# A change to a kernel

A Trainium2 kernel in Tile. Each change is traced through the code before it is run; then its result is given, and at the end why.

## The inputs

From the reference program:

~~~python
D_MODEL = 2048
BATCH = 1
SEQ = 256
DEPTH = 2
GRID_W = 64
CTX_LEN = 256
N_MIXERS = 2
EPS = 1e-6
RWKV_HEAD = 64
RWKV_HEADS = D_MODEL // RWKV_HEAD
RWKV_LORA = max(32, int(round(1.8 * D_MODEL ** 0.5 / 32)) * 32)
RWKV_GN_EPS = 64e-5
N_SHIFT_TARGETS = 6
RET_HEADS = 8
RET_QK_HEAD = D_MODEL // RET_HEADS
RET_V_DIM = 2 * D_MODEL
RET_V_HEAD = RET_V_DIM // RET_HEADS
RET_IN_DIM = 2 * D_MODEL + 2 * RET_V_DIM
RET_CHUNK = 64
ROPE_BASE = 10000.0
N_RWKV_LAYERS = (DEPTH + N_MIXERS - 1) // N_MIXERS
N_RET_LAYERS = DEPTH // N_MIXERS
kernel_name = "hybrid_rwkv7_retention_dit_trunk"
F32 = jnp.float32
_first_inputs = setup_inputs
~~~

The reference program's inputs, by name, type and shape:

~~~text
x: float32 [1, 256, 2048]
c: float32 [1, 2048]
ctx: float32 [1, 256, 2048]
c_ctx: float32 [2048]
ada_w: float32 [2, 2048, 6144]
ada_b: float32 [2, 6144]
norm_g: float32 [2, 2048]
rk_mix: float32 [1, 6, 2048]
rk_w_in: float32 [1, 4, 2048, 2048]
rk_w0: float32 [1, 2, 2048]
rk_w1: float32 [1, 2, 2048, 96]
rk_w2: float32 [1, 2, 96, 2048]
rk_a0: float32 [1, 2, 2048]
rk_a1: float32 [1, 2, 2048, 96]
rk_a2: float32 [1, 2, 96, 2048]
rk_k_k: float32 [1, 2048]
rk_k_a: float32 [1, 2048]
rk_r_k: float32 [1, 32, 64]
rk_ln_g: float32 [1, 2048]
rk_ln_b: float32 [1, 2048]
rk_w_out: float32 [1, 2048, 2048]
rt_w_in: float32 [1, 2048, 12288]
rt_decay_logit: float32 [1, 2, 8]
rt_gn_g: float32 [1, 4096]
rt_w_out: float32 [1, 4096, 2048]
final_g: float32 [2048]
~~~

## The kernel

This version passes the check below. Parts that the changes do not touch are left out, as marked.

~~~python
import math
from contextlib import ExitStack
import numpy as np
import concourse.bass as bass
import concourse.tile as tile
from concourse import mybir
F32 = mybir.dt.float32
F32R = mybir.dt.float32r
BF16 = mybir.dt.bfloat16
AF = mybir.ActivationFunctionType
ALU = mybir.AluOpType
PSUM = bass.MemoryType.PSUM
DRAM = bass.MemoryType.DRAM
D = 2048
KD = D // 128
T = 512
TL = 256
LORA = 96
CDEC = math.exp(-0.5)
GN_EPS = 64e-5
EPS = 1e-6
def shape_constants():
    f = np.float32
    c = {}
    c["ident"] = np.eye(128, dtype=f)
    m = np.ones((128, T), f)
    m[:, ::64] = 0
    c["cmask"] = m
# ... lines 29 to 31 left out
    c["ind2"] = ind
    bc = np.zeros((128, 4, 128), f)
    for q in range(4):
        bc[32 * q, q, :64] = -1
        bc[32 * q + 1, q, 64:] = -1
    c["bcsel"] = bc
# ... lines 38 to 42 left out
    msk = np.zeros((128, 2, 2, 128), f)
    ii = np.arange(64)[:, None]
    tt = np.arange(64)[None, :]
    for d in range(2):
# ... lines 47 to 50 left out
        for p in range(2):
            hb, hk = (1 - p) * 64, p * 64
            ck, cr = (1 - p) * 64, p * 64
            msk[hb:hb + 64, d, p, ck:ck + 64] = -1.0 * bk_
            msk[hb:hb + 64, d, p, cr:cr + 64] = br_
            msk[hk:hk + 64, d, p, ck:ck + 64] = kk_
            msk[hk:hk + 64, d, p, cr:cr + 64] = kr_
    c["msk"] = msk
    nf = 64
    inv = (10000.0 ** (-np.arange(nf, dtype=f) / f(nf))).astype(f)
    t = np.arange(TL)
    row = (t // 64).astype(f)
    col = (t % 64).astype(f)
    ang = np.concatenate([row[:, None] * inv, col[:, None] * inv], axis=-1).astype(f)
    c["cos"] = np.ascontiguousarray(np.cos(ang).T.astype(f))
    c["sin"] = np.ascontiguousarray(np.sin(ang).T.astype(f))
    n = np.arange(256)[None, None, :]
    mm = (np.arange(128)[:, None, None] + 128 * np.arange(2)[None, :, None])
    dist = np.zeros((128, 4, 2, 256), f)
    dist[:, 0] = np.maximum(n - mm, 0)
    dist[:, 1] = np.maximum(mm - n, 0)
    dist[:, 2] = n + 256 - mm
    dist[:, 3] = 256 - n + mm
    c["dist"] = dist
# ... lines 75 to 80 stand in the diff
        self.dbg = dbg or {}
        self.inv_eng = self.nc.gpsimd
    def dump(self, name, src, dst_sl=None):
        if name in self.dbg:
            d = self.dbg[name]
            self.nc.sync.dma_start(d if dst_sl is None else d[dst_sl], src)
    def setup(self, es):
        nc, tc, a = self.nc, self.tc, self.a
        self.dr = es.enter_context(tc.tile_pool(name="dr", bufs=1, space=DRAM))
        self.ps = es.enter_context(tc.tile_pool(name="ps", bufs=4, space=PSUM))
        self.cp = cp = es.enter_context(tc.tile_pool(name="cp", bufs=1))
        self.wr = es.enter_context(tc.tile_pool(name="wr", bufs=1))
        def const(name, shape, dt=F32):
            t = cp.tile(shape, F32, name="c_" + name, tag="c_" + name)
            nc.sync.dma_start(t, a[name])
            return t
        self.ident = const("ident", [128, 128])
        self.ind2 = const("ind2", [128, 32])
        self.selc = const("selc", [128, 2])
        self.vc = cp.tile([128, 4, 128], F32, name="vc")
        rows = [
            [("norm_g", 32), ("ada_b", 96)],
            [("rk_mix", 96), ("rk_w0", 32)],
            [("rk_a0", 32), ("rk_k_k", 16), ("rk_k_a", 16), ("rk_r_k", 16), ("rk_ln_g", 16),
# ... lines 105 to 108 left out
        with tc.tile_pool(name="vr", bufs=1) as vr:
            for b in (2, 3, 0, 1):
                n = sum(x[1] for x in rows[b])
                rt = vr.tile([128, 128], F32, name=f"rt{b}", tag=f"rt{b}")
                o = 0
                for name, k in rows[b]:
                    nc.sync.dma_start(rt[o:o + k, :], a[name].rearrange("(r c) -> r c", c=128))
                    self.col[name] = (b, o)
                    o += k
                pt = self.psum("c")
                nc.tensor.transpose(pt[:, :n], rt[:n, :], self.ident[:n, :n])
                nc.vector.tensor_copy(self.vc[:, b, :n], pt[:, :n])
        self.cst = cp.tile([128, KD, 32], F32, name="cst")
        nc.gpsimd.memset(self.cst, 0.0)
        sg = cp.tile([128, 2, KD], F32, name="sgc")
        for i, name in enumerate(("c", "c_ctx")):
            src = self.colv(name, 0, KD)
            nc.scalar.activation(sg[:, i, :], src, AF.Sigmoid)
            nc.vector.tensor_tensor(self.cst[:, :, i], src, sg[:, i, :], ALU.mult)
# ... lines 128 to 131 left out
        self.gs = cp.tile([128, 2, KD, 2], F32, name="gs")
    def colv(self, name, i, n=1):
        b, o = self.col[name]
        return self.vc[:, b, o + i:o + i + n]
    def psum(self, tag, name=None):
        bufs = {"acc": 4, "b": 2, "c": 2}[tag]
        return self.ps.tile([128, 512], F32, name=name or ("ps_" + tag), tag="ps_" + tag, bufs=bufs)
    def wraw(self):
        return self.wr.tile([128, 4, 512], F32, name="wraw", tag="wraw", bufs=2)
    def ada_block(self, i, b, pool=None):
        nc = self.nc
        pt = self.psum("b")
        for kq in range(4):
            w = self.wraw() if pool is None else pool.tile([128, 4, 512], F32, name="wada", tag="wada", bufs=4)
            nc.sync.dma_start(
                w, self.a["ada_w"][i, kq * 512:(kq + 1) * 512, b * 512:(b + 1) * 512]
                .rearrange("(k p) n -> p k n", p=128))
            for g in range(4):
                nc.tensor.matmul(pt[32 * g:32 * g + 32, :], self.cst[:, kq * 4 + g, :], w[:, g, :],
                                 start=(kq == 0), stop=(kq == 3))
        s = self.cp.tile([128, 512], F32, name="adas", tag="adas", bufs=1)
        nc.scalar.copy(s, pt)
        pc = self.psum("c")
# ... lines 155 to 157 left out
        bias = self.colv("ada_b", i * 48 + b * 4, 4)
        nc.vector.tensor_tensor(
            self.adac[:, i, b * 4:b * 4 + 4, :], pc[:, 0:8].rearrange("p (t j) -> p t j", j=2),
            bias.unsqueeze(2).broadcast_to([128, 4, 2]), ALU.add)
        if 4 <= b < 8:
            t0 = (b - 4) * 4
            nc.vector.scalar_tensor_tensor(
                self.gs[:, i, t0:t0 + 4, :], self.adac[:, i, b * 4:b * 4 + 4, :], 1.0,
                self.colv("norm_g", i * KD + t0, 4).unsqueeze(2).broadcast_to([128, 4, 2]),
                ALU.add, ALU.mult)
# ... lines 168 to 171 left out
    def split(self, hi, lo, src):
        self.nc.scalar.copy(hi, src)
        self.nc.vector.tensor_tensor(lo, src, hi.bitcast(F32), ALU.subtract)
    def wsplit(self, src):
        hi = self.wp.tile([128, 2, 512], F32R, name="whi", tag="whi", bufs=self.wb)
        lo = self.wp.tile([128, 2, 512], F32R, name="wlo", tag="wlo", bufs=self.wb)
        self.split(hi, lo, src)
        return hi, lo
    def gemm(self, *args, **kw):
        for _ in self.gemm_steps(*args, **kw):
            pass
    def gemm_steps(self, wsrc, xop, outs, nk=KD, ncol=512):
        nc = self.nc
        for kq in range(nk // 4):
            w = self.wraw()
            nc.sync.dma_start(w[:, :, :ncol], wsrc(kq).rearrange("(k p) n -> p k n", p=128))
            for k2 in range(2):
                hi = self.wp.tile([128, 2, 512], F32R, name="whi", tag="whi", bufs=self.wb)
                lo = self.wp.tile([128, 2, 512], F32R, name="wlo", tag="wlo", bufs=self.wb)
                self.split(hi[:, :, :ncol], lo[:, :, :ncol], w[:, 2 * k2:2 * k2 + 2, :ncol])
                for kk in range(2):
                    d = kq * 4 + k2 * 2 + kk
                    for pt, kind, sl, xs in outs:
                        for n, (x_, w_) in enumerate(((0, hi), (1, hi), (0, lo))):
                            st, sp = d == 0 and n == 0, d == nk - 1 and n == 2
                            xa = xop(d)[:, x_, xs]
                            wa = w_[:, kk, sl]
                            if kind == "w":
                                nc.tensor.matmul(pt, wa, xa, start=st, stop=sp)
# ... lines 201 to 203 left out
    def load_tokens(self, es):
        nc, tc = self.nc, self.tc
        self.xT = self.dr.tile([KD, 128, T], F32, name="xT")
        with tc.tile_pool(name="tok", bufs=1) as tp:
            xt = tp.tile([128, 4, D], F32, name="xt")
            ss = tp.tile([128, 4], F32, name="ssx")
            for m in range(4):
                src = self.a["x"] if m < 2 else self.a["ctx"]
# ... lines 212 to 216 left out
            for m in range(4):
                xn = tp.tile([128, D], F32, name="xn", tag="xn", bufs=2)
                nc.vector.tensor_scalar(xn, xt[:, m, :], ss[:, m:m + 1], None, ALU.mult)
                for dq in range(4):
                    pt = self.psum("acc")
# ... lines 222 to 226 left out
            for d in range(KD):
                pt = self.psum("acc")
                for m in range(4):
                    nc.tensor.transpose(pt[:, m * 128:(m + 1) * 128], xt[:, m, d * 128:(d + 1) * 128], self.ident)
                st = tp.tile([128, T], F32, name="xts", tag="xts", bufs=2)
                nc.scalar.copy(st, pt)
                nc.sync.dma_start(self.xT[d], st)
    def modulate(self, q):
        nc = self.nc
        for d in range(4 * q, 4 * q + 4):
            for j in range(2):
                hs = self.h[:, d, j * TL:(j + 1) * TL]
                nc.scalar.activation(hs, hs, AF.Identity, scale=self.gs[:, 0, d, j:j + 1], bias=self.shift(0, d, j))
    def ev(self):
        return self.xs.tile([128, T], F32, name="ev", tag="ev", bufs=4)
    def xop_tile(self):
        return self.xp.tile([128, 2, T], F32R, name="xop", tag="xop", bufs=16)
    def mix(self, j, d):
        nc = self.nc
        t = self.xs.tile([128, T], F32, name="xm", tag="xm", bufs=2)
        h = self.h[:, d, :]
        mx = self.colv("rk_mix", j * KD + d)
        nc.scalar.activation(t, h, AF.Copy, scale=self.omix[:, j * KD + d:j * KD + d + 1])
# ... lines 250 to 259 left out
        ctx = (t[:, TL + 1:], h[:, TL:T - 1]) if d < 8 else (t[:, TL:T - 1], h[:, TL + 1:])
        for o, hs in (lat, ctx):
            nc.vector.scalar_tensor_tensor(o, hs, mx, o, ALU.mult, ALU.add)
        x = self.xop_tile()
        self.split(x[:, 0, :], x[:, 1, :], t)
        return x
    def layer0_proj(self, es):
        nc, tc = self.nc, self.tc
        a = self.a
        full = slice(0, T)
        xs = [None] * KD
        xop = lambda d: xs[d]
        self.rT = self.dr.tile([KD, 128, T], F32, name="rT")
        self.gT = self.dr.tile([KD, 128, T], F32, name="gT")
        self.vD = self.dr.tile([KD, 128, 4, 128], F32, name="vD")
        self.vcD = self.dr.tile([KD, 128, 4, 128], F32, name="vcD")
        self.omix = self.xs.tile([128, 96], F32, name="omix")
        nc.vector.tensor_scalar(self.omix, self.colv("rk_mix", 0, 96), -1.0, 1.0, ALU.mult, ALU.add)
        def wcols(j, eg):
            return lambda kq: a["rk_w_in"][j, kq * 512:(kq + 1) * 512, eg * 512:(eg + 1) * 512]
        wa = ExitStack()
        wap = wa.enter_context(tc.tile_pool(name="wap", bufs=1))
        for eg in range(4):
            acc = [self.psum("acc") for _ in range(4)]
            steps = self.gemm_steps(wcols(0, eg), xop,
                                    [(acc[i], "w", slice(128 * i, 128 * i + 128), full) for i in range(4)])
            for q in range(4):
                if eg == 0:
# ... lines 288 to 293 left out
            for _ in steps:
                pass
            if eg == 0:
                wa.close()
            for i in range(4):
                st = self.ev()
                nc.scalar.copy(st, acc[i])
                nc.sync.dma_start(self.rT[4 * eg + i], st)
        self.lo1 = self.lop.tile([LORA, 4, T], F32, name="lo1")
        for which, j, wn in ((0, 4, "rk_w1"), (1, 5, "rk_a1")):
            for d in range(KD):
                xs[d] = self.mix(j, d)
            acc = [self.psum("acc") for _ in range(2)]
            w1 = a[wn]
            for kq in range(4):
                w = self.wraw()
                for n in range(2):
                    nc.sync.dma_start(w[:, :, n * 96:(n + 1) * 96],
                                      w1[n, kq * 512:(kq + 1) * 512, :].rearrange("(k p) n -> p k n", p=128))
                for k2 in range(2):
                    hi = self.wp.tile([128, 2, 512], F32R, name="whi", tag="whi", bufs=self.wb)
                    lo = self.wp.tile([128, 2, 512], F32R, name="wlo", tag="wlo", bufs=self.wb)
                    self.split(hi[:, :, :192], lo[:, :, :192], w[:, 2 * k2:2 * k2 + 2, :192])
                    for kk in range(2):
                        d = kq * 4 + k2 * 2 + kk
                        for n in range(2):
                            for m, (x_, w_) in enumerate(((0, hi), (1, hi), (0, lo))):
                                nc.tensor.matmul(acc[n][:LORA, :], w_[:, kk, n * 96:(n + 1) * 96], xs[d][:, x_, :],
                                                 start=(d == 0 and m == 0), stop=(d == KD - 1 and m == 2))
            for n in range(2):
                nc.scalar.activation(self.lo1[:, which * 2 + n, :], acc[n][:LORA, :], AF.Copy if which else AF.Tanh)
        for d in range(KD):
            xs[d] = self.mix(2, d)
        for eg in range(4):
            acc = [self.psum("acc") for _ in range(4)]
            self.gemm(wcols(2, eg), xop, [(acc[m], "x", slice(0, 512), slice(128 * m, 128 * m + 128)) for m in range(4)])
            for m in range(4):
                st = self.ev()
                nc.scalar.copy(st, acc[m])
                nc.sync.dma_start(self.vD[4 * eg:4 * eg + 4, :, m, :].rearrange("e p c -> p e c"),
                                  st.rearrange("p (e c) -> p e c", c=128))
                av = acc[m].rearrange("p (h v) -> p h v", v=64)
                mu = self.xs.tile([128, 8], F32, name="vmu", tag="vmu", bufs=2)
                nc.vector.tensor_reduce(mu, av, mybir.AxisListType.X, ALU.add)
                nc.vector.tensor_scalar(mu, mu, 1.0 / 64, None, ALU.mult)
                sc = self.ev()
                nc.vector.tensor_tensor(sc.rearrange("p (h v) -> p h v", v=64), av,
                                        mu.unsqueeze(2).broadcast_to([128, 8, 64]), ALU.subtract)
                nc.sync.dma_start(self.vcD[4 * eg:4 * eg + 4, :, m, :].rearrange("e p c -> p e c"),
                                  sc.rearrange("p (e c) -> p e c", c=128))
            self.ada_block(0, 8 + eg)
        for d in range(KD):
            xs[d] = self.mix(3, d)
        for eg in range(4):
            acc = [self.psum("acc") for _ in range(4)]
            self.gemm(wcols(3, eg), xop, [(acc[i], "w", slice(128 * i, 128 * i + 128), full) for i in range(4)])
            for i in range(4):
                st = self.ev()
                nc.scalar.activation(st, acc[i], AF.Sigmoid)
                s2 = self.ev()
                nc.vector.tensor_tensor(s2, acc[i], st, ALU.mult)
                nc.sync.dma_start(self.gT[4 * eg + i], s2)
        for d in range(KD):
            xs[d] = self.mix(1, d)
        self.kx = list(xs)
    def layer0_k(self):
        nc, tc, a = self.nc, self.tc, self.a
        full = slice(0, T)
        self.krD = self.dr.tile([KD, 2, 128, 1024], F32, name="krD")
        self.btD = self.dr.tile([KD, 2, 128, 1024], F32, name="btD")
# ... lines 364 to 499 stand in the diff
        self.Td = self.dr.tile([8, 2, 2, 2, 2, 8, 32, 32], F32, name="Td")
        self.T1d = self.dr.tile([8, 2, 2, 2, 8, 32, 32], F32, name="T1d")
        order = [[0, 1, 2, 3], [3, 2, 1, 0]]
        seq = [[4 + c for c in order[d]] + [c for c in order[d]] for d in range(2)]
        x1 = self.x1
        with tc.tile_pool(name="sp", bufs=1) as sp:
            st = {}
            ones = sp.tile([128, 32], F32, name="ones32")
            nc.vector.memset(ones, 1.0)
            def inverse(g):
                L = sp.tile([128, 32, 32], F32, name="invL", tag="invL")
                nc.sync.dma_start(L, self.Ld[g].rearrange("b e d p u i t -> (b e d p u) i t"))
                X = sp.tile([128, 32, 32], F32, name="invX", tag="invX")
                tmp = sp.tile([128, 32, 32], F32, name="invT", tag="invT")
                nc.gpsimd.memset(X, 0.0)
                nc.gpsimd.memset(X.rearrange("p a b -> p (a b)")[:, ::33], 1.0)
                for t in range(1, 32):
                    lrow = L[:, 0:t, t].unsqueeze(1).broadcast_to([128, t, t])
                    self.inv_eng.tensor_tensor(tmp[:, 0:t, 0:t], X[:, 0:t, 0:t], lrow, ALU.mult)
                    nc.vector.tensor_reduce(X[:, 0:t, t], tmp[:, 0:t, 0:t], mybir.AxisListType.X, ALU.add)
                nc.sync.dma_start(self.Td[g].rearrange("b e d p u i t -> (b e d p u) i t"), X)
                Y = sp.tile([128, 32, 32], F32, name="invT", tag="invT")[0:64]
                nc.vector.tensor_copy(Y, X[0:64].rearrange("p j t -> p t j"))
                nc.sync.dma_start(self.T1d[g].rearrange("e d p u i t -> (e d p u) i t"), Y)
            def loads(e):
                S = st[e] = {"uv": [], "kr": [], "bt": [], "in": [], "tt": []}
                for d in range(2):
                    it = sp.tile([128, 2, 4, 2, 128], F32, name="it", tag="it", bufs=4)
                    nc.sync.dma_start(it.rearrange("p a b c d -> p (a b c d)"), self.itD[e, d])
                    S["in"].append(it)
                    kr = sp.tile([128, 4, 2, 128], F32, name="kr", tag="kr", bufs=3)
                    nc.sync.dma_start(kr.rearrange("p a b c -> p (a b c)"), self.krD[e, d])
                    S["kr"].append(kr)
                    bt = sp.tile([128, 2, 4, 128], F32, name="bt", tag="bt", bufs=3)
                    nc.sync.dma_start(bt.rearrange("p a b c -> p (a b c)"), self.btD[e, d])
                    S["bt"].append(bt)
                    w = sp.tile([128, 2, 4, 128], F32, name="uv", tag="uv", bufs=3)
                    for p in range(2):
                        ps_ = slice(64 * p, 64 * p + 64)
                        nc.sync.dma_start(w[ps_, p, :, :], self.vcD[e, ps_])
                    S["uv"].append(w)
            def tinv(e):
                S = st[e]
                for d in range(2):
                    tt = sp.tile([128, 8, 64], F32, name="tt", tag="tt", bufs=4)
                    t1 = sp.tile([128, 8, 32], F32, name="t1", tag="t1", bufs=2)
                    S["tt"].append(tt)
                    xs = sp.tile([128, 8, 32], F32, name="x21", tag="x21", bufs=1)
                    px = self.psum("c")
                    it = S["in"][d]
                    for p in range(2):
                        hb = 64 * (1 - p)
                        for blk in range(2):
                            r0 = hb + 32 * blk
                            nc.sync.dma_start(tt[r0:r0 + 32, :, 32 * blk:32 * blk + 32],
                                              self.Td[e // 2, blk, e % 2, d, p].rearrange("u i t -> i u t"))
                        nc.gpsimd.memset(tt[hb + 32:hb + 64, :, 0:32], 0.0)
                        nc.sync.dma_start(t1[hb:hb + 32], self.T1d[e // 2, e % 2, d, p].rearrange("u i t -> i u t"))
                    for u in range(8):
                        for p in range(2):
                            hb = 64 * (1 - p)
                            nc.tensor.matmul(px[hb + 32:hb + 64, 32 * u:32 * u + 32],
                                             it[hb:hb + 32, p, u // 2, u % 2, hb + 32:hb + 64], t1[hb:hb + 32, u, :],
                                             start=True, stop=True)
                    for p in range(2):
                        hb = 64 * (1 - p)
                        r = slice(hb + 32, hb + 64)
                        nc.scalar.copy(xs[r], px[r, 0:256].rearrange("p (u c) -> p u c", c=32))
                    py = self.psum("c")
                    for u in range(8):
                        for p in range(2):
                            hb = 64 * (1 - p)
                            nc.tensor.matmul(py[hb:hb + 32, 32 * u:32 * u + 32], xs[hb + 32:hb + 64, u, :],
                                             tt[hb + 32:hb + 64, u, 32:64], start=True, stop=True)
                    for p in range(2):
                        hb = 64 * (1 - p)
                        r = slice(hb, hb + 32)
                        nc.scalar.copy(tt[r, :, 32:64], py[r, 0:256].rearrange("p (u c) -> p u c", c=32))
# ... lines 578 to 583 left out
            def scan(e):
                S = st[e]
                uv = S["uv"]
                S["o"] = o = sp.tile([128, 4, 128], F32, name="o", tag="o", bufs=2)
                for s in range(8):
# ... lines 589 to 592 left out
                    B = [slice(64 * (1 - p), 64 * (1 - p) + 64) for m, p in mp]
                    V = [slice(64 * p, 64 * p + 64) for m, p in mp]
                    zs = [None, None]
                    for d in range(2):
                        m, p = mp[d]
                        zo[d] = self.psum("acc")
                        if s > 0:
                            nc.tensor.matmul(zo[d][:, 0:128], S["kr"][d][:, m, p, :], sbd[d, s % 2], start=True, stop=False)
                        for h in range(2):
                            nc.tensor.matmul(zo[d][B[d], 64 * h:64 * h + 64], S["in"][d][V[d], p, m, h, B[d]],
# ... lines 603 to 605 left out
                        nc.scalar.activation(zs[d][B[d], :], zo[d][B[d], 0:128], AF.Copy, scale=-1.0)
                    for d in range(2):
                        m, p = mp[d]
                        us[d] = self.psum("acc")
                        for h in range(2):
                            nc.tensor.matmul(us[d][B[d], 64 * h:64 * h + 64], S["tt"][d][B[d], 2 * m + h, :],
                                             zs[d][B[d], 64 * h:64 * h + 64], start=True, stop=True)
                        nc.scalar.copy(uv[d][B[d], p, m, :], us[d][B[d], 0:128])
# ... lines 614 to 621 left out
                                nc.tensor.matmul(us[d][64 * h:64 * h + 64, 256:320], S["bt"][d][:, p, m, 64 * h:64 * h + 64],
                                                 uv[d][:, p, m, 64 * h:64 * h + 64], start=True, stop=True)
# ... lines 624 to 640 left out
            def back(e):
                S = st.pop(e)
                o = S["o"]
                og = o.rearrange("p m (h v) -> p (m h) v", v=64)
                bc = lambda z: z.unsqueeze(2).broadcast_to([128, 8, 64])
# ... lines 646 to 661 left out
                bt = sp.tile([128, T], F32, name="gsq", tag="gsq", bufs=2)
                nc.scalar.activation(bt, pv, AF.Identity, bias=self.colv("rk_ln_b", e))
                pt = self.psum("c")
# ... lines 665 to 670 left out
            def out_chunk(j, eg):
# ... lines 672 to 682 left out
                for k2 in range(2):
                    hi, lo = self.wsplit(w[:, 2 * k2:2 * k2 + 2, :])
                    wh.append(hi)
                    wl.append(lo)
                for i in range(4):
                    e = 4 * eg + i
                    pt = self.psum("b")
# ... lines 690 to 725 left out
    def layer1_in(self):
# ... lines 727 to 729 left out
        with tc.tile_pool(name="op", bufs=1) as op:
# ... lines 731 to 734 left out
            pb = self.psum("c")
# ... lines 736 to 739 left out
            for d in range(KD):
                xn = op.tile([128, T], F32, name="xn1", tag="xn1", bufs=2)
                nc.vector.tensor_tensor(xn, x1[:, d, :], rs, ALU.mult)
                for j in range(2):
                    sl = slice(TL * j, TL * j + TL)
                    nc.scalar.activation(xn[:, sl], xn[:, sl], AF.Identity, scale=self.gs[:, 1, d, j:j + 1],
                                         bias=self.shift(1, d, j))
# ... lines 747 to 749 left out
    def retention(self):
# ... lines 751 to 753 left out
        with tc.tile_pool(name="rp", bufs=1) as rp:
# ... lines 755 to 784 left out
            for h in range(8):
# ... lines 786 to 792 left out
                t1 = rp.tile([128, 2, TL], F32, name="dt1", tag="dt1")
# ... lines 794 to 796 left out
                acc = [self.psum("acc") for _ in range(4)]
                lat, full = slice(0, TL), slice(0, T)
                self.gemm_qk(h, acc)
                qr = rp.tile([128, 2, TL], F32, name="qr", tag="qr", bufs=1)
                kr = rp.tile([128, 2, T], F32, name="krt", tag="krt", bufs=1)
                for dst, p0, p1 in ((qr, acc[0], acc[1]), (kr, acc[2], acc[3])):
                    ta = rp.tile([128, TL], F32, name="ra", tag="ra", bufs=2)
                    tb = rp.tile([128, TL], F32, name="rb", tag="rb", bufs=2)
# ... lines 805 to 808 left out
                    tb = rp.tile([128, TL], F32, name="rb", tag="rb", bufs=2)
# ... lines 810 to 814 left out
                acc = [self.psum("acc") for _ in range(4)]
# ... lines 816 to 820 left out
                at = rp.tile([128, 4, TL], F32, name="at", tag="at", bufs=1)
                for m in range(4):
                    pt = self.psum("b")
# ... lines 824 to 827 left out
                acc = [self.psum("acc") for _ in range(2)]
# ... lines 829 to 849 left out
                for k in range(4):
                    pt = self.psum("b")
# ... lines 852 to 856 left out
    def gemm_qk(self, h, acc):
        nc, a = self.nc, self.a
        for kq in range(4):
# ... lines 860 to 864 left out
            for k2 in range(2):
                hi, lo = self.wsplit(w[:, 2 * k2:2 * k2 + 2, :])
# ... lines 867 to 874 left out
    def final(self):
        nc, tc, a = self.nc, self.tc, self.a
        with tc.tile_pool(name="fp", bufs=1) as fp:
# ... lines 878 to 883 left out
            for q in range(4):
                pt = self.psum("c")
# ... lines 886 to 890 left out
            for q in range(4):
                xl = fp.tile([128, 4, TL], F32, name="xl", tag="xl", bufs=2)
                nc.sync.dma_start(xl, self.x1D[4 * q:4 * q + 4].rearrange("e p t -> p e t"))
                for m in range(2):
                    pt = self.psum("c")
# ... lines 896 to 906 left out
            for cg in range(4):
                acc = [self.psum("acc") for _ in range(2)]
# ... lines 909 to 927 left out
    def build(self):
        tc, nc = self.tc, self.nc
        with ExitStack() as es:
            self.setup(es)
            self.ec = self.cp.tile([128, KD, 2, 8], F32, name="ec")
            self.sb = self.cp.tile([128, KD, 8], F32, name="sb")
# ... lines 934 to 938 left out
            with tc.tile_pool(name="wp", bufs=1) as self.wp, tc.tile_pool(name="lop", bufs=1) as self.lop, \
                    tc.tile_pool(name="xp", bufs=1) as self.xp:
# ... lines 941 to 947 left out
            with tc.tile_pool(name="wp1", bufs=1) as self.wp:
# ... lines 949 to 951 left out
            with tc.tile_pool(name="xp2", bufs=1) as self.xp:
# ... lines 953 to 988 left out
~~~

## The check

Each version is built for the chip and then run in the instruction-level simulator with its race detector on. The run must end, and the outputs must be finite and agree with the reference within bounds. A version can fail by a data race, a semaphore race, a deadlock, NaN or inf, wrong values, a read of memory that it has not written, or a refusal by the build. The simulator fills memory that was never written with NaN and refuses most reads of bytes that still belong to an earlier tile. Tile gives a tile its slot at its first write; tiles of one tag take their slots in the order in which the code first writes them, while other ready work may be reordered; a deadlock over slots is found when the kernel is built.

## Change 1, to the kernel above

~~~diff
--- before.py
+++ after.py
@@ -75,6 +75,29 @@
     c["ones"] = np.ones((128, 128), f)
     return c
 CONSTS = shape_constants()
+class Wheel:
+    def __init__(self, k):
+        self.k, self.ev, self.last = k, [], {}
+    def at(self, t, fn):
+        self.ev.append((t, len(self.ev), fn))
+    def run(self):
+        tc, nc = self.k.tc, self.k.nc
+        for _, _, fn in sorted(self.ev, key=lambda x: x[:2]):
+            ins = nc.cur_bb.bb.instructions
+            n0 = len(ins)
+            fn()
+            ins = nc.cur_bb.bb.instructions
+            for i in ins[n0:]:
+                e = i.engine
+                if e not in PINNED:
+                    continue
+                if e in self.last:
+                    tc.add_manual_dep(i, self.last[e], mybir.DependencyInfo(
+                        mybir.DependencyClass.NoSync, mybir.DependencyReason.DATA), reason="line")
+                self.last[e] = i.name
+        self.ev = []
+PINNED = (mybir.EngineType.PE, mybir.EngineType.DVE, mybir.EngineType.Activation)
+KT1 = 47.0
 class K:
     def __init__(self, tc, a, dbg=None):
         self.tc, self.nc, self.a = tc, tc.nc, a
@@ -364,136 +387,249 @@
         self.itD = self.dr.tile([KD, 2, 128, 2048], F32, name="itD")
         self.Ld = self.dr.tile([8, 2, 2, 2, 2, 8, 32, 32], F32, name="Ld")
         with tc.tile_pool(name="kp", bufs=1) as kp:
-            def g():
-                return kp.tile([128, T], F32, name="g", tag="g", bufs=18)
+            def g(tag, bufs):
+                return kp.tile([128, T], F32, name=tag, tag=tag, bufs=bufs)
             cmask = kp.tile([128, T], BF16, name="cmask")
-            cm = g()
+            cm = g("em", 2)
             nc.sync.dma_start(cm, a["cmask"])
             nc.vector.tensor_copy(cmask, cm)
             msk = kp.tile([128, 2, 2, 128], BF16, name="msk")
-            mf = g()
+            mf = g("em", 2)
             nc.sync.dma_start(mf, a["msk"].rearrange("p a b c -> p (a b c)"))
             nc.vector.tensor_copy(msk.rearrange("p a b c -> p (a b c)"), mf)
-            bcf = g().rearrange("p (q c) -> p q c", q=4)
-            nc.sync.dma_start(bcf, a["bcsel"])
-            bcs = kp.tile([128, 4, 128], F32R, name="bcs")
-            nc.scalar.copy(bcs, bcf)
             rki = kp.tile([128, KD, 2], F32, name="rki")
             for h in range(2):
                 nc.vector.tensor_scalar(rki[:, :, h], self.colv("rk_r_k", 0, KD), self.ind2[:, h:h + 1], None, ALU.mult)
             omka = kp.tile([128, KD], F32, name="omka")
             nc.vector.tensor_scalar(omka, self.colv("rk_k_a", 0, KD), -1.0, 1.0, ALU.mult, ALU.add)
+            nkk = kp.tile([128, KD], F32, name="nkk")
+            nc.vector.tensor_scalar(nkk, self.colv("rk_k_k", 0, KD), -1.0, None, ALU.mult)
             ep = []
             for d_ in range(2):
-                for b_ in range(2):
-                    e = kp.tile([128, 8, 65], F32, name=f"ep{d_}{b_}", tag=f"ep{d_}{b_}")
-                    nc.gpsimd.memset(e[:, :, 64 * d_], 1.0)
-                    ep.append(e)
+                e = kp.tile([128, 8, 65], F32, name=f"ep{d_}", tag=f"ep{d_}")
+                nc.gpsimd.memset(e[:, :, 64 * d_], 1.0)
+                ep.append(e)
             l2 = [a["rk_w2"], a["rk_a2"]]
-            def front(e, d, bk, kr):
-                nc.sync.dma_start(self.krD[e, d], kr.rearrange("p a b c -> p (a b c)"))
-                bv = bk.rearrange("p m (q x) c -> p m q (x c)", q=2)
-                kv = kr.rearrange("p m (q x) c -> p m q (x c)", q=2)
-                for p in range(2):
-                    bt = kp.tile([128, 4, 128], F32, name="bt", tag="bt", bufs=3)
-                    it = kp.tile([128, 4, 2, 128], F32, name="it", tag="it", bufs=3)
-                    pts = [self.psum("b"), self.psum("b")]
+            W = Wheel(self)
+            v4 = lambda z: z.rearrange("p (m q t) -> p m q t", q=2, t=64)
+            def gemm(n, t0, t1):
+                st = {"acc": None}
+                dt = (t1 - t0) / 4
+                def load(q):
+                    def f():
+                        w = self.wraw().rearrange("p k n -> p (k n)").rearrange("p (k n) -> p k n", n=256)
+                        nc.sync.dma_start(w, a["rk_w_in"][1, q * 1024:(q + 1) * 1024, n * 256:(n + 1) * 256]
+                                          .rearrange("(k p) n -> p k n", p=128))
+                        st["w", q] = w
+                    return f
+                def split(kq):
+                    def f():
+                        src = st["w", kq // 2][:, 4 * (kq % 2):4 * (kq % 2) + 4, :]
+                        hi, lo = [self.wp.tile([128, 4, 256], F32R, name=x, tag=x, bufs=self.wb) for x in ("whi", "wlo")]
+                        self.split(hi, lo, src)
+                        st["s", kq] = hi, lo
+                    return f
+                def mm(d, i, m):
+                    def f():
+                        if st["acc"] is None:
+                            st["acc"] = [self.psum("acc") for _ in range(2)]
+                        x_, w_ = ((0, 0), (1, 0), (0, 1))[m]
+                        nc.tensor.matmul(st["acc"][i], st["s", d // 4][w_][:, d % 4, 128 * i:128 * i + 128],
+                                         self.kx[d][:, x_, :], start=(d == 0 and m == 0), stop=(d == KD - 1 and m == 2))
+                    return f
+                for q in range(2):
+                    W.at(t0 + 2 * q * dt - 12, load(q))
+                for kq in range(4):
+                    W.at(t0 + kq * dt - 3, split(kq))
+                for j in range(96):
+                    W.at(t0 + (j + 0.5) * dt / 24, mm(j // 6, (j // 3) % 2, j % 3))
+                return st
+            def pair(P, G, b, T4):
+                st = {}
+                def evac(i):
+                    def f():
+                        kt = g("kt", 4)
+                        nc.scalar.copy(kt, G["acc"][i])
+                        k2 = g("k2", 2)
+                        nc.scalar.activation(k2, kt, AF.Square, scale=self.colv("rk_k_k", 2 * P + i))
+                        st["kt", i], st["k2", i] = kt, k2
+                    return f
+                def norm(i):
+                    def f():
+                        if i == 0:
+                            st["pn"] = self.psum("c")
+                        for m in range(4):
+                            nc.tensor.matmul(st["pn"][:, 8 * i + 2 * m:8 * i + 2 * m + 2],
+                                             st["k2", i][:, 128 * m:128 * m + 128], self.ind2[:, 0:2], start=True, stop=True)
+                    return f
+                def rn1():
+                    st["rn"] = kp.tile([128, 8, 2], F32, name="rn", tag="rn", bufs=2)
+                    nc.vector.tensor_scalar(st["rn"].rearrange("p a h -> p (a h)"), st["pn"][:, 0:16], 1e-24, None, ALU.max)
+                def rn2():
+                    nc.scalar.activation(st["rn"], st["rn"], AF.Sqrt)
+                    nc.vector.reciprocal(st["rn"], st["rn"])
+                def tile_(i, bi):
+                    e = 2 * P + i
+                    S = {}
+                    def loads():
+                        S["rt"] = rt = g("rt", 2)
+                        nc.sync.dma_start(rt, self.rT[e])
+                        S["lw"] = lw = g("lw", 2)[:LORA, :].rearrange("p (n c) -> p n c", n=4)
+                        for n in range(4):
+                            nc.sync.dma_start(lw[:, n, :], l2[n // 2][n % 2, :, e * 128:(e + 1) * 128])
+                    def rb():
+                        S["rb"] = t = g("nb", 2)
+                        nc.scalar.copy(t.rearrange("p (a v) -> p a v", v=64),
+                                       st["rn"][:, 4 * i:4 * i + 4, :].rearrange("p a h -> p (a h)").unsqueeze(2)
+                                       .broadcast_to([128, 8, 64]))
+                    def bc():
+                        S["pb"] = pb = self.psum("c")
+                        for m in range(4):
+                            nc.tensor.transpose(pb[:, 128 * m:128 * m + 128], S["rb"][:, 128 * m:128 * m + 128], self.ident)
+                    def kk():
+                        S["kk"] = g("kk", 2)
+                        nc.vector.scalar_tensor_tensor(S["kk"], st["kt", i], nkk[:, e:e + 1], S["pb"], ALU.mult, ALU.mult)
+                    def lora(d, w):
+                        def f():
+                            S["lp", d, w] = pt = self.psum("c")
+                            nc.tensor.matmul(pt, S["lw"][:, 2 * w + d, :], self.lo1[:, 2 * w + d, :], start=True, stop=True)
+                        return f
+                    def sig(d, w):
+                        def f():
+                            t = g(("sw", "av")[w], (3, 5)[w])
+                            nc.scalar.activation(t, S["lp", d, w], AF.Sigmoid, bias=self.colv(("rk_w0", "rk_a0")[w], d * KD + e))
+                            S["sa"[w], d] = t
+                        return f
+                    def pr1():
+                        S["pr"] = pr = g("k2", 2)
+                        nc.vector.tensor_tensor(pr, S["a", 0], S["a", 1], ALU.add)
+                    def pr2():
+                        nc.vector.tensor_tensor(S["pr"], S["pr"], S["rt"], ALU.mult)
+                    def bon():
+                        S["pp"] = pb2 = self.psum("c")
+                        for m in range(4):
+                            nc.tensor.matmul(pb2[:, 2 * m:2 * m + 2], S["pr"][:, 128 * m:128 * m + 128], rki[:, e, :],
+                                             start=True, stop=True)
+                    def bon2():
+                        nc.vector.tensor_copy(self.sb[:, e, :], S["pp"][:, 0:8])
+                    W.at(bi - 8, loads)
+                    for k, (d, w) in enumerate(((0, 0), (0, 1), (1, 0), (1, 1))):
+                        W.at(bi + 0.8 + 1.3 * k, lora(d, w))
+                        W.at(bi + 1.8 + 1.3 * k, sig(d, w))
+                    W.at(bi + 5.1, rb)
+                    W.at(bi + 6.2, bc)
+                    W.at(bi + 7, kk)
+                    for d in range(2):
+                        unit(i, e, d, S, bi + 6 + d * T4)
+                    W.at(bi + 6 + T4 + 6.4, pr1)
+                    W.at(bi + 6 + T4 + 7.0, pr2)
+                    W.at(bi + 6 + T4 + 8.6, bon)
+                    W.at(bi + 6 + T4 + 10, bon2)
+                def unit(i, e, d, S, ub):
+                    st_ = -1 if d else 1
+                    E = ep[d]
+                    Ein = E[:, :, (1 - d):(65 - d)].rearrange("p (m q) t -> p m q t", q=2)
+                    Eex = E[:, :, d:64 + d].rearrange("p (m q) t -> p m q t", q=2)
+                    U = {}
+                    def scan():
+                        cs = S["s", d]
+                        nc.vector.tensor_tensor_scan(cs[:, ::st_], cmask, cs[:, ::st_], 0.0, ALU.mult, ALU.add)
+                    def exps():
+                        cs = S["s", d]
+                        nc.scalar.activation(E[:, :, (1 - d):(65 - d)], cs.rearrange("p (c t) -> p c t", t=64), AF.Exp,
+                                             scale=-CDEC)
+                        U["em"] = g("em", 2)
+                        nc.scalar.activation(U["em"], cs, AF.Exp, scale=CDEC)
+                    def nb():
+                        U["nb"] = g("nb", 2)
+                        nc.vector.tensor_tensor(U["nb"], S["kk"], S["a", d], ALU.mult)
+                        nc.scalar.activation(S["a", d], S["a", d], AF.Identity, scale=self.colv("rk_k_a", e),
+                                             bias=omka[:, e:e + 1])
+                    def kd():
+                        nc.vector.tensor_tensor(S["a", d], S["a", d], st["kt", i], ALU.mult)
+                    def krz():
+                        U["kr"] = kp.tile([128, 4, 4, 64], F32, name="kr", tag="kr", bufs=2)
+                        nc.vector.tensor_tensor(U["kr"][:, :, 1:3, ::st_], v4(S["kk"]), Eex, ALU.mult)
+                    def kro():
+                        nc.vector.tensor_tensor(U["kr"][:, :, 0::3, :], v4(S["rt"]), Ein, ALU.mult)
+                        nc.vector.tensor_copy(self.ec[:, e, d, :], E[:, :, 64 if d == 0 else 0])
+                    def bkb():
+                        U["bk"] = kp.tile([128, 4, 4, 64], F32, name="bk", tag="bk", bufs=2)
+                        nc.vector.tensor_tensor(U["bk"][:, :, 1:3, ::st_], v4(U["nb"]), v4(U["em"]), ALU.mult)
+                    def bkk():
+                        nc.vector.tensor_tensor(U["bk"][:, :, 0::3, :], v4(S["a", d]), v4(U["em"]), ALU.mult)
+                    def store():
+                        nc.sync.dma_start(self.krD[e, d], U["kr"].rearrange("p a b c -> p (a b c)"))
+                    W.at(ub, scan)
+                    W.at(ub + 0.7, exps)
+                    W.at(ub + 1.2, nb)
+                    W.at(ub + 2.2, kd)
+                    W.at(ub + 2.8, krz)
+                    W.at(ub + 3.4, bkb)
+                    W.at(ub + 4.0, kro)
+                    W.at(ub + 4.6, bkk)
+                    W.at(ub + 7, store)
+                    for p in range(2):
+                        front(e, d, p, U, ub + 5.6 + p * T4 / 2)
+                def front(e, d, p, U, fb):
+                    F = {}
+                    bv = lambda: U["bk"].rearrange("p m (q x) c -> p m q (x c)", q=2)
+                    kv = lambda: U["kr"].rearrange("p m (q x) c -> p m q (x c)", q=2)
+                    def intra(m):
+                        def f():
+                            if m == 0:
+                                F["pts"] = [self.psum("b"), self.psum("b")]
+                            for h in range(2):
+                                hs = slice(64 * h, 64 * h + 64)
+                                nc.tensor.matmul(F["pts"][h][:, 128 * m:128 * m + 128], bv()[hs, m, p, :], kv()[hs, m, p, :],
+                                                 start=True, stop=True)
+                        return f
+                    def mask(h):
+                        def f():
+                            if h == 0:
+                                F["it"] = kp.tile([128, 4, 2, 128], F32, name="it", tag="it", bufs=2)
+                            nc.vector.tensor_tensor(F["it"][:, :, h, :], F["pts"][h].rearrange("p (u c) -> p u c", c=128),
+                                                    msk[:, d, p, :].unsqueeze(1).broadcast_to([128, 4, 128]), ALU.mult)
+                        return f
+                    def tr():
+                        F["pt"] = self.psum("c")
+                        for m in range(4):
+                            nc.tensor.transpose(F["pt"][:, 128 * m:128 * m + 128], bv()[:, m, p, :], self.ident)
+                    def tre():
+                        F["bt"] = bt = kp.tile([128, 4, 128], F32, name="bt", tag="bt", bufs=2)
+                        nc.scalar.copy(bt, F["pt"].rearrange("p (m c) -> p m c", c=128))
+                    def store():
+                        it, hb = F["it"], 64 * (1 - p)
+                        for blk in range(2):
+                            r0 = hb + 32 * blk
+                            src = it[r0:r0 + 32, :, :, hb + 32 * blk:hb + 32 * blk + 32].rearrange("i m h t -> i (m h) t")
+                            nc.sync.dma_start(self.Ld[e // 2, blk, e % 2, d, p].rearrange("u i t -> i u t"), src)
+                        nc.sync.dma_start(self.itD[e, d][:, 1024 * p:1024 * p + 1024], it.rearrange("p b c d -> p (b c d)"))
+                    def store2():
+                        nc.sync.dma_start(self.btD[e, d][:, 512 * p:512 * p + 512], F["bt"].rearrange("p b c -> p (b c)"))
                     for m in range(4):
-                        for h in range(2):
-                            hs = slice(64 * h, 64 * h + 64)
-                            nc.tensor.matmul(pts[h][:, 128 * m:128 * m + 128], bv[hs, m, p, :], kv[hs, m, p, :],
-                                             start=True, stop=True)
-                    for h in range(2):
-                        nc.vector.tensor_tensor(it[:, :, h, :], pts[h].rearrange("p (u c) -> p u c", c=128),
-                                                msk[:, d, p, :].unsqueeze(1).broadcast_to([128, 4, 128]), ALU.mult)
-                    hb = 64 * (1 - p)
-                    for blk in range(2):
-                        r0 = hb + 32 * blk
-                        src = it[r0:r0 + 32, :, :, hb + 32 * blk:hb + 32 * blk + 32].rearrange("i m h t -> i (m h) t")
-                        nc.sync.dma_start(self.Ld[e // 2, blk, e % 2, d, p].rearrange("u i t -> i u t"), src)
-                    pt = self.psum("c")
-                    for m in range(4):
-                        nc.tensor.transpose(pt[:, 128 * m:128 * m + 128], bv[:, m, p, :], self.ident)
-                    nc.scalar.copy(bt, pt.rearrange("p (m c) -> p m c", c=128))
-                    nc.sync.dma_start(self.itD[e, d][:, 1024 * p:1024 * p + 1024], it.rearrange("p b c d -> p (b c d)"))
-                    nc.sync.dma_start(self.btD[e, d][:, 512 * p:512 * p + 512], bt.rearrange("p b c -> p (b c)"))
-            def prep(e, i, kt, rh):
-                pb = self.psum("c")
-                for n in range(2):
-                    nc.tensor.matmul(pb, bcs[0:64, i, :], rh[:, n, :], start=(n == 0), stop=(n == 1))
-                kk = g()
-                nc.vector.scalar_tensor_tensor(kk, kt, self.colv("rk_k_k", e), pb, ALU.mult, ALU.mult)
-                rt = g()
-                nc.sync.dma_start(rt, self.rT[e])
-                lw = g()[:LORA, :].rearrange("p (n c) -> p n c", n=4)
-                for n in range(4):
-                    nc.sync.dma_start(lw[:, n, :], l2[n // 2][n % 2, :, e * 128:(e + 1) * 128])
-                sws, avs = [], []
-                for d_ in range(2):
-                    for li, wn, lst in ((d_, "rk_w0", sws), (2 + d_, "rk_a0", avs)):
-                        pt = self.psum("acc")
-                        nc.tensor.matmul(pt, lw[:, li, :], self.lo1[:, li, :], start=True, stop=True)
-                        t = g()
-                        nc.scalar.activation(t, pt, AF.Sigmoid, bias=self.colv(wn, d_ * KD + e))
-                        lst.append(t)
-                kds = []
-                for d_ in range(2):
-                    sw, av = sws[d_], avs[d_]
-                    cs = g()
-                    st_ = -1 if d_ else 1
-                    nc.vector.tensor_tensor_scan(cs[:, ::st_], cmask, sw[:, ::st_], 0.0, ALU.mult, ALU.add)
-                    E = ep[2 * d_ + e % 2]
-                    nc.scalar.activation(E[:, :, (1 - d_):(65 - d_)], cs.rearrange("p (c t) -> p c t", t=64), AF.Exp,
-                                         scale=-CDEC)
-                    em = g()
-                    nc.scalar.activation(em, cs, AF.Exp, scale=CDEC)
-                    nc.vector.tensor_copy(self.ec[:, e, d_, :], E[:, :, 64 if d_ == 0 else 0])
-                    Ein = E[:, :, (1 - d_):(65 - d_)].rearrange("p (m q) t -> p m q t", q=2)
-                    Eex = E[:, :, d_:64 + d_].rearrange("p (m q) t -> p m q t", q=2)
-                    v4 = lambda z: z.rearrange("p (m q t) -> p m q t", q=2, t=64)
-                    bk = kp.tile([128, 4, 4, 64], F32, name="bk", tag="bk", bufs=2)
-                    kr = kp.tile([128, 4, 4, 64], F32, name="kr", tag="kr", bufs=2)
-                    nb = g()
-                    nc.vector.tensor_tensor(nb, kk, av, ALU.mult)
-                    nc.vector.tensor_tensor(bk[:, :, 1:3, ::st_], v4(nb), v4(em), ALU.mult)
-                    nc.vector.tensor_tensor(kr[:, :, 1:3, ::st_], v4(kk), Eex, ALU.mult)
-                    kd = av
-                    nc.vector.tensor_scalar(kd, av, self.colv("rk_k_a", e), omka[:, e:e + 1], ALU.mult, ALU.add)
-                    nc.vector.tensor_tensor(kd, kd, kt, ALU.mult)
-                    kds.append(kd)
-                    nc.vector.tensor_tensor(bk[:, :, 0::3, :], v4(kd), v4(em), ALU.mult)
-                    nc.vector.tensor_tensor(kr[:, :, 0::3, :], v4(rt), Ein, ALU.mult)
-                    front(e, d_, bk, kr)
-                pr = g()
-                nc.vector.tensor_tensor(pr, kds[0], kds[1], ALU.add)
-                nc.vector.tensor_tensor(pr, pr, rt, ALU.mult)
-                pb2 = self.psum("c")
-                for m in range(4):
-                    nc.tensor.matmul(pb2[:, 2 * m:2 * m + 2], pr[:, 128 * m:128 * m + 128], rki[:, e, :],
-                                     start=True, stop=True)
-                nc.vector.tensor_copy(self.sb[:, e, :], pb2[:, 0:8])
-            for eg in range(8):
-                acc = [self.psum("acc") for _ in range(2)]
-                self.gemm(lambda kq: a["rk_w_in"][1, kq * 512:(kq + 1) * 512, eg * 256:(eg + 1) * 256],
-                          lambda d: self.kx[d],
-                          [(acc[i], "w", slice(128 * i, 128 * i + 128), full) for i in range(2)], ncol=256)
-                ks = []
-                pss = self.psum("c")
+                        W.at(fb + 0.5 * m, intra(m))
+                    W.at(fb + 2.1, mask(0))
+                    W.at(fb + 2.7, mask(1))
+                    W.at(fb + 2.5, tr)
+                    W.at(fb + 3.2, tre)
+                    W.at(fb + 4.2, store2)
+                    W.at(fb + 4.3, store)
                 for i in range(2):
-                    kt = kp.tile([128, T], F32, name="kt", tag="kt", bufs=4)
-                    nc.scalar.copy(kt, acc[i])
-                    ks.append(kt)
-                    k2 = g()
-                    nc.scalar.activation(k2, kt, AF.Square, scale=self.colv("rk_k_k", 2 * eg + i))
-                    nc.tensor.matmul(pss[32 * i:32 * i + 32, :], self.ind2, k2, start=True, stop=True)
-                rn = g()[0:64]
-                nc.vector.tensor_scalar(rn, pss[0:64], 1e-24, None, ALU.max)
-                nc.scalar.activation(rn, rn, AF.Sqrt)
-                nc.vector.reciprocal(rn, rn)
-                rh = kp.tile([64, 2, T], F32R, name="rh", tag="rh")
-                self.split(rh[:, 0, :], rh[:, 1, :], rn)
+                    W.at(b + 0.7 * i, evac(i))
+                    W.at(b + 2.2 + 0.7 * i, norm(i))
+                W.at(b + 3.4, rn1)
+                W.at(b + 3.8, rn2)
                 for i in range(2):
-                    prep(2 * eg + i, i, ks[i], rh)
+                    tile_(i, b + 2 * T4 * i)
+            T0, T1 = 21.0, KT1
+            t = 0.0
+            for n in range(8):
+                dur = T0 if n == 0 else T1
+                st = gemm(n, t, t + dur)
+                t += dur
+                pair(n, st, t, T1 / 4)
+            W.run()
     def scans(self):
         nc, tc, a = self.nc, self.tc, self.a
         self.yT = self.dr.tile([KD, 128, T], F32, name="yT")
~~~

### Trace

1. The diff, hunk by hunk.
- Hunk 1: `Wheel` sorts closures by (time, insertion) and chains PE, DVE and ACT instructions with NoSync edges. `KT1 = 47`.
- Hunk 2a: tag "g" (18 slots) becomes em 2, kt 4, k2 2, rt 2, lw 2, nb 2, kk 2, sw 3, av 5. `bcs` and `rh` go, `nkk` and `rn` arrive. `ep` drops from 4 tiles to 2. `it` and `bt` drop to 2 slots.
- Hunk 2b: new `gemm` with `w` [128,8,256] and hi/lo [128,4,256].
- Hunk 2c: the norm uses [128,2] matmuls and transposes. LoRA moves from "acc" (4 slots) to "c" (2 slots). The scan runs in place.

2. The wheel. `tc.add_manual_dep(i, self.last[e], ...)` gets an instruction and a name, the same form as `add_manual_dep(from_inst, to_inst.name, ...)`. The edge direction is not printed. The intended reading is taken: each instruction follows the previous one of its engine. Dependencies then point backward in trace order, unless a tile is allocated while every slot of its tag has an accessor traced later. Each tag is counted for that below.

3. Timeline. T4 = 11.75. Pair P starts at b = 21+47P. Tiles start at bi = b and b+23.5, units at bi+6 and bi+17.75, fronts at ub+5.6 and ub+11.475. Gemm n≥1 spans the same 47 units as pair n−1.

4. Gemm. `w` rows `q*1024 + k*128 + p`; `split(kq)` takes k = 4(kq%2)..+3 of `w[kq//2]`, so d = 4kq + d%4, which matches `kx[d]`. For n=0 (dt 5.25) the loads fall at −12 and −1.5 and the splits at −3, 2.25, 7.5, 12.75. Gemm 1 loads at 9 and 32.5. At 9, the tile loaded at −12 was last read at 2.25, so wraw peaks at 2 live of 2. whi: split kq+1 comes 3 units before the matmuls of kq end, so 2 slots are needed. The setting of `self.wb` is left out. The tile is 4 KiB, as before. "acc": gemm 1 allocates near 21.2 while gemm 0's pair is evacuated at 21 and 21.7, at most 4 of 4.

5. PSUM "c" (2 slots), offsets from b. Write to last read:
- lora 0.8–1.8, 2.1–3.1; pn 2.2–3.4; lora 3.4–4.4, 4.7–5.7; pb 6.2–7.
- tr of the previous tile's last front (fb = −23.5+17.75+11.475 = 5.725): 8.225–8.925. Its `bon` runs at −23.5+26.35 = 2.85, read by `bon2` at 4.25.

Does `bon` collide? At 2.85 the live tiles are lora(0,1) (2.1–3.1) and pn (2.2–3.4). For P≥1, `pp` is a third tile. This holds for P=1: pair 0's tile 1 has bi = 44.5, so `bon` is at 70.85. Pair 1 has b = 68, with lora at 70.1, norm(0) at 70.2, norm(1) at 70.9, sig at 71.1 and rn1 at 71.4.

6. Following that. PE chain: lora (70.1), norm0 (70.2), bon (70.85), norm1 (70.9). `pp` needs the lora slot or the pn slot. pn is released after norm1, which is pinned behind bon, so that slot is blocked. The lora slot is released by `sig(0,1)` on ACT at 71.1. That reads only the lora matmul, already issued, and needs an "av" slot. Its ACT predecessors must not depend on bon: `tre` of the front with fb = 62.25+5.6 = 67.85 sits at 71.05 on ACT, just before sig. Step 5 missed this front. Its `tr` is at 70.35 and takes `self.psum("c")`.

7. Corrected "c" order: lora(0,1) 70.1, pn 70.2, `F["pt"]` 70.35, pp 70.85. At 70.35 both slots are held.
- The lora slot is freed by `sig(0,1)` at 71.1 on ACT.
- The ACT chain puts `tre` (67.85+3.2 = 71.05) before that sig.
- `tre` reads `F["pt"]`, which `tr` cannot write without a slot.
- The pn slot is freed by `rn1` (DVE, 71.4), which reads `pn[:, 0:16]` and needs norm1 (PE, 70.9). The PE chain puts norm1 after `tr`.

Cycle one: tr → lora slot → sig → tre → tr. Cycle two: tr → pn slot → rn1 → norm1 → tr. Neither slot can come free.

8. Arithmetic check. Pair 0, tile 1: bi = 21+2·11.75 = 44.5. `unit(..., bi + 6 + d * T4)` with d=1 gives 62.25. `front(..., ub + 5.6 + p * T4 / 2)` with p=0 gives 67.85. `W.at(fb + 2.5, tr)` is 70.35 and `W.at(fb + 3.2, tre)` is 71.05. Pair 1: t = 21+47 = 68. `bi + 0.8 + 1.3 * k` with k=1 is 70.1, and `bi + 1.8 + 1.3` is 71.1. `b + 2.2 + 0.7 * i` gives 70.2 and 70.9. The margin between tre and sig is 0.05, well above rounding. `bufs = {"acc": 4, "b": 2, "c": 2}` is unchanged. If the edges ran the other way, they would oppose the data dependencies and also form a cycle.

9. Is anything met earlier? Inside pair 0, pn (23.2–24.4) overlaps lora(0,1) (23.1–24.1). `rn1` and lora(1,0) both fall near 24.4, when the lora(0,1) slot is free. At tile 1 (44.5): lora 46.6–47.6, tr 46.85–47.55, `bon` 47.35 is third. It waits for tre or sig, and both depend only on earlier PE work; lora at 47.9 takes the other slot. That resolves, so the first cycle is at 70.35.

10. SBUF tags.
- k2: evac at 68 and 68.7 against `pr` of tile 1 (pr1 at 44.5+24.15 = 68.65, last read by bon 70.85). Order: k2₀ 68, pr 68.65, k2₁ 68.7, three tiles for two slots. k2₁ waits for norm0 (70.2, PE), while ACT is stalled. Before norm0 on PE is lora(0,1) at 70.1, which needs a "c" slot: lora(0,0) holds one, and the other is free since `tre` at 65.175. norm0 then needs pn's slot, and both are held by lora tiles whose sigs (69.8, 71.1) sit behind the stalled Square on ACT. So a cycle closes already at 68.7: Square → norm0 → c slot → sig → Square. The other k2 slot needs bon, later still on PE. This comes before step 7's cycle and has the same class.
- rt: tile 0 is read until pr2 at bi+24.75. The tile two later loads at bi+39, so two slots suffice.

11. Values and operands. `pn[t, 8i+2m+h]` is the head sum, assuming `ind2` columns 0:2 are head indicators; those lines are left out. `rb` broadcast then transposed gives pb[h·64+v, t]. `nkk` carries the −1 that `bcsel` held. `ep[d]`: exps of the next tile follows `kro` by 20 units. The in-place scan has identical in and out patterns. The h matmuls go to separate "b" tiles. None of this is reached.

12. Weighing. Two slot cycles follow from the printed times, the slot counts and the pinned engine order. One is on k2 with "c" at 68.7, the other on "c" at 70.35. Both are independent of timing, and a deadlock over slots is found at build. The forecast is a deadlock. A builder error in `Wheel.run` or an SBUF overflow is possible but not shown.

Verdict before the run: it deadlocks (chance of passing: 4 in 100).

### Result

The version deadlocked.

~~~text
DeadlockException: Deadlock detected!
Tile lw_5882 (needed by I-5883, InstDMACopy from kernel.py::479) is waiting for a slot of tag 'lw' (without tag= or offset=, a tile's tag is its name) of pool 'kp' (bufs=2); all of that tag's slots are held by lw_5405, lw_5655.
Tile wraw_5848 (needed by I-5849, InstDMACopy from kernel.py::421) is waiting for a slot of tag 'wraw' (without tag= or offset=, a tile's tag is its name) of pool 'wr' (bufs=2); all of that tag's slots are held by wraw_5371, wraw_5621.
Tile k2_5490 (needed by I-5491, InstActivation from kernel.py::454) is waiting for a slot of tag 'k2' (without tag= or offset=, a tile's tag is its name) of pool 'kp' (bufs=2); all of that tag's slots are held by k2_5479, k2_5486.
Tile rt_5880 (needed by I-5881, InstDMACopy from kernel.py::476) is waiting for a slot of tag 'rt' (without tag= or offset=, a tile's tag is its name) of pool 'kp' (bufs=2); all of that tag's slots are held by rt_5403, rt_5653.
Tile ps_c_5509 (needed by I-5510, InstMatmult from kernel.py::462) is waiting for a slot of tag 'ps_c' (without tag= or offset=, a tile's tag is its name) of pool 'ps' (bufs=2); all of that tag's slots are held by ps_c_5493, ps_c_5507.
If the tiles on a line above must be live at the same time, raise bufs= for their tag or give some of them another tag.
  line 1120, in kernel: with tile.TileContext(nc, **TCKW) as tc:
~~~

## Trying a fix

Step 10 found it: k2_5490 is the second Square's tile, k2_5479 and k2_5486 the first Square's and `pr`; ps_c_5509 is `pn`, barred by lora tiles ps_c_5493 and ps_c_5507. Lora belongs back on "acc"; delaying `pr` and `bon` also avoids step 7's crowding. lw, wraw and rt only wait behind.

~~~diff
--- before.py
+++ after.py
@@ -492,5 +492,5 @@
                     def lora(d, w):
                         def f():
-                            S["lp", d, w] = pt = self.psum("c")
+                            S["lp", d, w] = pt = self.psum("acc")
                             nc.tensor.matmul(pt, S["lw"][:, 2 * w + d, :], self.lo1[:, 2 * w + d, :], start=True, stop=True)
                         return f
@@ -522,8 +522,8 @@
                     for d in range(2):
                         unit(i, e, d, S, bi + 6 + d * T4)
-                    W.at(bi + 6 + T4 + 6.4, pr1)
-                    W.at(bi + 6 + T4 + 7.0, pr2)
-                    W.at(bi + 6 + T4 + 8.6, bon)
-                    W.at(bi + 6 + T4 + 10, bon2)
+                    W.at(bi + 6 + T4 + 8.4, pr1)
+                    W.at(bi + 6 + T4 + 9.0, pr2)
+                    W.at(bi + 6 + T4 + 10.0, bon)
+                    W.at(bi + 6 + T4 + 11.4, bon2)
                 def unit(i, e, d, S, ub):
                     st_ = -1 if d else 1
~~~

From the next b, `pr1` falls at 2.65, after norm0 at 2.2, so k2 holds two tiles. On "c", pn and `tr` end by 3.4 and 3.05, before `bon` at 4.25. Lora starts at 0.8, after both evacuations; "acc" then holds at most three. `rt` and av stay within their slots, and no space is added. Left-out lines and values or races never reached before are the remaining risk. Chance of passing: 77 in 100.

The patched version passed the check.

The run confirms that the patched version builds and passes the check; it was not run on a chip. The patch cures the fault. The "acc" move and the four delays were run only together, so none is proven alone. By the printed times the "acc" move already breaks the cycle. The later `pr1`, `pr2`, `bon` and `bon2` give up their earlier places in the order. A third k2 slot alone would not do: the Square would no longer stall, and by the printed times the cycle of step 7 on "c" would then be met.

## Why change 1 failed

The rule is the message's: a tile waits while all slots of its tag are held. `Wheel.run` turns such a wait into a cycle when, for every held slot, the reader that would free it stands behind the waiting instruction, directly on one engine or through another engine's chain, here with a second slot wait.

Before the change, the Squares and `pr` drew from `bufs=18`, LoRA stood on "acc", and no order was pinned.

On a chip. The build stops while the instructions are being ordered, so no program exists and nothing reaches a chip.

The trace in hindsight. Step 10 decided it: its chain from Square through `norm(0)`, a "c" slot and `sig` holds.

Step 5, "`pp` is a third tile": it is the fourth, since `tr` takes "c" at 70.35; step 7 corrects this. Step 9, "the first cycle is at 70.35": the first is at 68.7; step 10 corrects this. Step 2, "Each tag is counted": only wraw, whi, acc, c, k2 and rt were. Step 1 lists kt among the tags split from "g", but kt already had its own tag with `bufs=4`.

The cycle of step 7 is never reached and is not run alone. The guess on edge direction in steps 2 and 8 fits the message, and no builder error came first. Step 4 rested on the left-out `self.wb`, step 11 on the left-out `ind2` lines; the patched version, which leaves both as they are, passes.

To carry over. When a change pins the instruction order of each engine and splits a deep tag into shallow ones, list the first write and last read of every tile per tag on one timeline, including the overlap between consecutive loop trips. Wherever live tiles exceed `bufs`, check whether the readers that free a slot sit behind the waiting instruction through any engine's chain. In that check, count as still live every tile whose last reader is behind the wait, even if the timeline ends it earlier: lora(0,0) ends at 69.8 on paper, but still holds its "c" slot when `pn` asks at 70.2.
